# A change to a kernel

A Trainium2 kernel in Tile for eight cores. Each change is traced through the code before it is run; then its result is given, and at the end why.

## The inputs

From the reference program:

~~~python
D_MODEL = 2048
BATCH = 1
SEQ = 256
DEPTH = 2
HEAD_DIM = 128
ROPE_DIM = HEAD_DIM // 4
ROPE_THETA = 500000.0
A_Q_HEADS = 16
A_KV_HEADS = 4
IDX_HEADS = 16
IDX_DIM = 64
IDX_ROPE_DIM = IDX_DIM // 4
TOPK_MAX = 256
B_GROUPS = ((128, 1), (512, 4), (2048, 16))
B_Q_HEADS = 16
B_KV_HEADS = 4
D_FF = 4 * D_MODEL
Q_BLOCK = 128
EPS = 1e-6
N_A = DEPTH // 2
N_B = DEPTH - N_A
A_Q_W = A_Q_HEADS * HEAD_DIM
A_KV_W = A_KV_HEADS * HEAD_DIM
A_QI_W = IDX_HEADS * IDX_DIM
A_IN_W = A_Q_W + 2 * A_KV_W + A_QI_W + IDX_DIM + IDX_HEADS
A_SPLITS = (A_Q_W, A_Q_W + A_KV_W, A_Q_W + 2 * A_KV_W, A_Q_W + 2 * A_KV_W + A_QI_W,
            A_Q_W + 2 * A_KV_W + A_QI_W + IDX_DIM)
B_Q_W = len(B_GROUPS) * B_Q_HEADS * HEAD_DIM
B_KV_W = B_KV_HEADS * HEAD_DIM
B_OUT_W = B_Q_HEADS * HEAD_DIM
kernel_name = "yoco_dsa_dilated_hybrid"
_drawn_inputs = setup_float32
def setup_float32(seed: int = 0) -> dict:
    key = jax.random.key(0)
    ks = jax.random.split(key, 13)
    def w(k, shape):
        return jax.random.normal(k, shape, jnp.float32) * (shape[-2] ** -0.5)
    def gain(k, shape):
        return 1.0 + 0.01 * jax.random.normal(k, shape, jnp.float32)
    return {
        'x': jax.random.normal(ks[0], (BATCH, SEQ, D_MODEL), jnp.float32),
        'a_attn_norm': gain(ks[1], (N_A, D_MODEL)),
        'a_w_in': w(ks[2], (N_A, D_MODEL, A_IN_W)),
        'a_w_out': w(ks[3], (N_A, A_Q_W, D_MODEL)),
        'kv_norm': gain(ks[4], (D_MODEL,)),
        'w_kv': w(ks[5], (D_MODEL, 2 * B_KV_W)),
        'b_attn_norm': gain(ks[6], (N_B, D_MODEL)),
        'b_w_q': w(ks[7], (N_B, D_MODEL, B_Q_W)),
        'b_w_out': w(ks[8], (N_B, B_OUT_W, D_MODEL)),
        'mlp_norm': gain(ks[9], (DEPTH, D_MODEL)),
        'w_up': w(ks[10], (DEPTH, D_MODEL, D_FF)),
        'w_down': w(ks[11], (DEPTH, D_FF, D_MODEL)),
        'final_norm': gain(ks[12], (D_MODEL,)),
    }
def setup_float32(seed=0):
    import zlib
    import numpy as np
    out = dict(_drawn_inputs(seed))
    spreads = {}
    factors = {'kv_norm': 24.421, 'b_attn_norm': 27.425, 'mlp_norm': 4.87, 'final_norm': 34.055}
    for name, (base, spread) in spreads.items():
        noise = np.random.default_rng([zlib.crc32(name.encode()), seed]).standard_normal(out[name].shape)
        drawn = base * np.exp(spread * noise) if base else spread * noise
        out[name] = __import__('jax').numpy.asarray(drawn.astype(out[name].dtype))
    for name, factor in factors.items():
        out[name] = (out[name] * factor).astype(out[name].dtype)
    return out
def setup_inputs():
    return {k: jnp.asarray(v).astype(jnp.bfloat16) for k, v in setup_float32(0).items()}
~~~

## The kernel

This version passes the check below. Parts that the changes do not touch are left out, as marked.

~~~python
import numpy as np
import ml_dtypes
import concourse.bass as bass
from concourse import mybir
F32 = mybir.dt.float32
F16 = mybir.dt.float16
U16 = mybir.dt.uint16
BF16 = mybir.dt.bfloat16
ACT = mybir.ActivationFunctionType
ALU = mybir.AluOpType
AX = mybir.AxisListType.X
GROUPS = [list(range(8))]
AXES = ("core_a", "core_b", "hbm")
SCALE = 128.0 ** -0.5
EPS = 1e-6
NEG = -1e30
PW = 256
def input_shard_spec():
    return {
        "a_w_out": (None, None, AXES),
        "b_w_out": (None, None, AXES),
        "w_up": (None, None, AXES),
        "w_down": (None, AXES, None),
    }
def _rope(rot):
    inv = 500000.0 ** (-np.arange(0, rot, 2, dtype=np.float64) / rot)
    ang = np.arange(256, dtype=np.float64)[:, None] * inv[None]
    c, s = np.cos(ang), np.sin(ang)
    return np.concatenate([c, c], 1), np.concatenate([-s, s], 1)
# ... lines 30 to 53 left out
def kernel(tc, ins, outs):
    nc = tc.nc
    PE = nc.tensor
    DVE = nc.vector
    SC = nc.scalar
    POOL = nc.gpsimd
# ... lines 60 to 66 left out
    with ExitStack() as st:
        cp = st.enter_context(tc.sbuf_pool(name="cp", bufs=1))
        wp = st.enter_context(tc.sbuf_pool(name="wp", bufs=1))
        lp = st.enter_context(tc.sbuf_pool(name="lp", bufs=1))
        sp = st.enter_context(tc.sbuf_pool(name="sp", bufs=1))
        ap_ = st.enter_context(tc.sbuf_pool(name="ap", bufs=2))
        pacc = st.enter_context(tc.psum_pool(name="pacc", bufs=2))
        patt = st.enter_context(tc.psum_pool(name="patt", bufs=2))
        psm = st.enter_context(tc.psum_pool(name="psm", bufs=2))
        xt = [sp.tile([128, 2048], BF16, name=f"xt{t}", tag=f"y{t}") for t in range(2)]
# ... lines 77 to 79 left out
        cbf = cp.tile([128, 512 + 1152], BF16, name="cbf")
        nc.scalar.dma_start(out=cbf[:, 0:128], in_=cbf_d[:, 0:128])
        gld = cp.tile([16, 128], BF16, name="gld")
        nc.scalar.dma_start(out=gld[:, :], in_=ins["a_attn_norm"][0].rearrange("(k p) -> k p", p=128))
        c32 = cp.tile([128, 192], F32, name="c32")
        nc.scalar.dma_start(out=c32[:], in_=c32_d[:, :])
        nc.scalar.dma_start(out=cbf[:, 128:512], in_=cbf_d[:, 128:512])
        CI = c32[:, 0:32].rearrange("p (t c) -> p t c", t=2)
        SI = c32[:, 32:64].rearrange("p (t c) -> p t c", t=2)
        CH = c32[:, 64:128].rearrange("p (t c) -> p t c", t=2)
        SH = c32[:, 128:192].rearrange("p (t c) -> p t c", t=2)
        IBF = cbf[:, 0:128]
        CAUS = [cbf[:, 128:256], cbf[:, 256:512]]
        win = ins["a_w_in"][0].rearrange("(k p) c -> p k c", p=128)
        w1 = wp.tile([128, 16, 1024], BF16, name="w1", tag="w1")
        wix, wqa, woa = w1[:, :, 0:208], w1[:, :, 208:720], w1[:, :, 720:976]
        for k0 in (0, 4, 8, 12):
# ... lines 97 to 102 left out
        for k0 in range(0, 16, 2):
# ... lines 104 to 107 left out
        xsl = cp.tile([128, 2, 256], BF16, name="xsl")
        nc.sync.dma_start(out=xsl[:], in_=ins["x"][0].rearrange("(t p) c -> p t c", p=128)[:, :, bass.ds(pid * 256, 256)])
        gld2 = cp.tile([8, 128], BF16, name="gld2")
# ... lines 111 to 116 left out
        for k0 in range(0, 16, 4):
            ks = slice(k0, k0 + 4)
            nc.sync.dma_start(out=woa[:, ks, :], in_=ins["a_w_out"][0].rearrange("(k p) c -> p k c", p=128)[:, ks, :])
        def load_up(i):
            w = wp.tile([128, 16, 1024], BF16, name="wup", tag="wup")
            src = ins["w_up"][i].rearrange("(k p) c -> p k c", p=128)
            for c0 in (0, 512):
                for k0 in range(0, 16):
                    nc.sync.dma_start(out=w[:, k0, c0 : c0 + 512], in_=src[:, k0, c0 : c0 + 512])
            return w
        def load_dn(i):
            w = wp.tile([128, 8, 2048], BF16, name="wdn", tag="wdn")
            src = ins["w_down"][i].rearrange("(k p) c -> p k c", p=128)
            for c0 in range(0, 2048, 512):
                for k0 in range(0, 8):
                    nc.sync.dma_start(out=w[:, k0, c0 : c0 + 512], in_=src[:, k0, c0 : c0 + 512])
            return w
        wup0 = load_up(0)
        wdn0 = load_dn(0)
        nc.sync.dma_start(out=cbf[:, 512:], in_=cbf_d[:, 512:])
        MB = cbf[:, 512:]
        wob = wp.tile([128, 16, 256], BF16, name="wob")
        for k0 in range(0, 16, 4):
            ks = slice(k0, k0 + 4)
            nc.sync.dma_start(out=wob[:, ks, :], in_=ins["b_w_out"][0].rearrange("(k p) c -> p k c", p=128)[:, ks, :])
        gm = cp.tile([128, 128], F32, name="gm")
        nc.sync.dma_start(out=gm[:], in_=gm_d[:, :])
        GM = gm[:, :]
        selc = cp.tile([128, 8, 128], F16, name="selc")
        nc.sync.dma_start(out=selc[:], in_=selc_d[:, :].rearrange("p (c m) -> p c m", c=8))
        gfin = cp.tile([128, 256], BF16, name="gfin")
# ... lines 148 to 150 left out
        wqb = wp.tile([128, 16, 1024], BF16, name="wqb", tag="w1")
        bq = ins["b_w_q"][0].rearrange("(k p) (g c) -> p k g c", p=128, g=3)
        for k0 in range(0, 16, 4):
            ks = slice(k0, k0 + 4)
            for g in range(3):
                nc.sync.dma_start(out=wqb[:, ks, g * 256 : (g + 1) * 256], in_=bq[:, ks, g, bass.ds(pid * 256, 256)])
        wkv = ins["w_kv"].rearrange("(k p) c -> p k c", p=128)
        for k0 in range(0, 16, 4):
            ks = slice(k0, k0 + 4)
            nc.sync.dma_start(out=wqb[:, ks, 768:896], in_=wkv[:, ks, bass.ds(kvh * 128, 128)])
            nc.sync.dma_start(out=wqb[:, ks, 896:1024], in_=wkv[:, ks, bass.ds(kvh * 128 + 512, 128)])
        bufA = [lp.tile([128, 8, 512], F16, name=f"bufA{t}") for t in range(2)]
        idxl = [lp.tile([128, 8, 128 * (t + 1)], F32, name=f"idxl{t}") for t in range(2)]
# ... lines 164 to 166 left out
        bufC = [lp.tile([128, 8, 256], F16, name=f"bufC{t}") for t in range(2)]
        bufD = [b[:, :, 256:512] for b in bufA]
# ... lines 169 to 171 left out
        hresr = [lp.tile([128, 256], F16, name=f"hresr{t}") for t in range(2)]
        bufS = [lp.tile([128, 8, 2], F16, name=f"bufS{t}") for t in range(2)]
        shared = bufA + idxl + bufC + hresr + bufS
        mh = cp.tile([128, 1], F32, name="mh")
        POOL.memset(mh[:], -0.5)
        ONEt = cp.tile([128, 128], F32, name="one")
        POOL.memset(ONEt[:], 1.0)
        ONE = ONEt[:, :]
        cc = st.enter_context(tc.collective(replica_groups=GROUPS, shared_outs=[b[:] for b in shared], sems=40))
        sems = list(cc.sems)
        ET = mybir.EngineType
        st.enter_context(tc.manual_schedule(engines={ET.PE, ET.DVE, ET.Activation}))
        def send(dst, src, **pat):
            sem = sems.pop(0)
            inc = cc.remote_dma_broadcast_einops(dst, src, remote_sem=sem, **pat)
            return lambda: cc.wait_inc(sem, inc, acquire=[dst])
        I32t = cp.tile([128, 128], F32, name="I32")
        I16t = cp.tile([128, 128], F16, name="I16")
        I32, I16 = I32t[:, :], I16t[:, :]
        pg = psm.tile([128, 16], BF16, name="pg", tag="sm")
        PE.transpose(pg[:], gld[:, :], IBF[0:16, 0:16])
        gA = cp.tile([128, 16], F32, name="gA")
# ... lines 194 to 196 left out
        hown = cp.tile([128, 2, 256], F32, name="hown")
        def rstd_of(total):
            ms = ap_.tile([128, 1], F32, name="ms")
            DVE.tensor_scalar(ms[:], total, 1.0 / 2048, EPS, ALU.mult, ALU.add)
            r = ap_.tile([128, 1], F32, name="rstd", bufs=6)
            POOL.tensor_tensor(r[:], ms[:], mh[:], ALU.pow)
            return r
        def ss_total(ssv):
            tot = ap_.tile([128, 1], F32, name="tot")
            DVE.tensor_reduce(tot[:], ssv, mybir.AxisListType.XY, ALU.add)
            return rstd_of(tot[:])
        def xk(t, k, lo):
            o = (k % 2) * 256 + lo * 128
            return bufA[t][:, k // 2, o : o + 128]
        xv = [b[:].rearrange("p a (j l c) -> p (a j) l c", j=2, l=2) for b in bufA]
        def x_quarter(t, q):
            px = (pacc if q % 2 else psm).tile([128, 4, 128], BF16, name="px", tag="acc" if q % 2 else "sm")
            for i in range(4):
                k = q * 4 + i
                PE.transpose(px[:, i, :], xt[t][:, k * 128 : k * 128 + 128], IBF)
            xg = ap_.tile([128, 4, 128], F32, name="xg", tag="zr")
            DVE.tensor_tensor(xg[:], px[:], gA[:, q * 4 : q * 4 + 4, None].to_broadcast([128, 4, 128]), ALU.mult)
            hi = xv[t][:, q * 4 : q * 4 + 4, 0, :]
            SC.activation(hi, xg[:], ACT.Copy)
            eng = DVE if q % 2 else POOL
            eng.tensor_tensor(xv[t][:, q * 4 : q * 4 + 4, 1, :], xg[:], hi, ALU.subtract)
        def x_rstd(t):
            s2 = ap_.tile([128, 2], F32, name="s2")
            for h in range(2):
                junk = ap_.tile([128, 1024], BF16, name="junk", tag="zr")
                SC.activation(junk[:], xt[t][:, h * 1024 : h * 1024 + 1024], ACT.Square, accum_out=s2[:, h : h + 1])
            return ss_total(s2[:, None, :])
        kiT = cp.tile([128, 256], F32, name="kiT")
        def idx_mm(t, pi):
            n = 0
            for q in range(4):
                for lo in range(2):
                    for k in range(q * 4, q * 4 + 4):
                        PE.matmul(pi[:], lhsT=xk(t, k, lo), rhs=wix[:, k, :], start=n == 0, stop=n == 31)
                        n += 1
                yield
        def idx_rope(t, pi):
            ix = ap_.tile([128, 256], F32, name="ix", tag="sq")
            SC.activation(ix[:, 0:192], pi[:, 0:192], ACT.Copy, scale=rstdA[t][:, 0:1])
            SC.activation(ix[:, 192:256], pi[:, 128:192], ACT.Copy, scale=rstdA[t][:, 0:1])
            w2 = ap_.tile([128, 2], F32, name="w2")
            DVE.tensor_scalar(w2[:], pi[:, bass.ds(pid * 2 + 192, 2)], rstdA[t][:, 0:1], None, ALU.mult)
            hv = ix[:].rearrange("p (h c) -> p h c", h=4)
            a = ap_.tile([128, 4, 16], F32, name="ra")
            b = ap_.tile([128, 4, 16], F32, name="rb")
            DVE.tensor_tensor(a[:], hv[:, :, 0:16], CI[:, t, None, :].to_broadcast([128, 4, 16]), ALU.mult)
            DVE.tensor_tensor(b[:, :, 0:8], hv[:, :, 8:16], SI[:, t, None, 0:8].to_broadcast([128, 4, 8]), ALU.mult)
            DVE.tensor_tensor(b[:, :, 8:16], hv[:, :, 0:8], SI[:, t, None, 8:16].to_broadcast([128, 4, 8]), ALU.mult)
            DVE.tensor_tensor(hv[:, :, 0:16], a[:], b[:], ALU.add)
            return ix, w2
        def idx_score(t, ix, w2):
            K = 128 * (t + 1)
            pk = psm.tile([128, 2, 128], F32, name="pk", tag="sm")
            PE.transpose(pk[:, 0, :], ix[:, 128:256], I32)
            PE.transpose(pk[:, 1, :], ix[:, 0:128], I32)
            qiT = ap_.tile([128, 128], F32, name="qiT", tag="rbc")
            SC.activation(kiT[:, t * 128 : t * 128 + 128], pk[:, 0, :], ACT.Copy)
            DVE.tensor_copy(qiT[:], pk[:, 1, :])
            ps = []
            for h in range(2):
                pscore = patt.tile([128, 256], F32, name="pscore", tag="att")
                PE.matmul(pscore[:, 0:K], lhsT=qiT[h * 64 : h * 64 + 64, :], rhs=kiT[h * 64 : h * 64 + 64, 0:K], start=True, stop=True)
                ps.append(pscore)
            rl = ap_.tile([128, 256], F32, name="rl", tag="peB")
            SC.activation(rl[:, 0:K], ps[1][:, 0:K], ACT.Relu)
            pa = ap_.tile([128, 256], F32, name="pa", tag="pT")
            DVE.tensor_scalar(pa[:, 0:K], ps[0][:, 0:K], 0.0, w2[:, 0:1], ALU.max, ALU.mult)
            pay = sp.tile([128, 128 * (t + 1)], F32, name=f"payi{t}", tag=f"u{t}")
            DVE.scalar_tensor_tensor(pay[:], rl[:, 0:K], w2[:, 1:2], pa[:, 0:K], ALU.mult, ALU.add)
            return send(idxl[t][:, 0:8, :].bitcast(U16), pay[:].bitcast(U16), repeat="R p c -> S p R c")
        def rope_evac(pq, nh, t, rs, dst):
            cr = ap_.tile([128, 32], F32, name="cr")
            sr = ap_.tile([128, 32], F32, name="sr")
            DVE.tensor_scalar(cr[:], CH[:, t, :], rs[:, 0:1], None, ALU.mult)
            DVE.tensor_scalar(sr[:], SH[:, t, :], rs[:, 0:1], None, ALU.mult)
            a = ap_.tile([128, nh, 32], F32, name="qa", tag=f"qa{nh}")
            b = ap_.tile([128, nh, 32], F32, name="qb", tag=f"qb{nh}")
            yield
            SC.activation(dst, pq, ACT.Copy, scale=rs[:, 0:1])
            DVE.tensor_tensor(a[:], pq[:, :, 0:32], cr[:, None, :].to_broadcast([128, nh, 32]), ALU.mult)
            yield
            DVE.tensor_tensor(b[:, :, 0:16], pq[:, :, 16:32], sr[:, None, 0:16].to_broadcast([128, nh, 16]), ALU.mult)
            yield
            DVE.tensor_tensor(b[:, :, 16:32], pq[:, :, 0:16], sr[:, None, 16:32].to_broadcast([128, nh, 16]), ALU.mult)
            yield
            DVE.tensor_tensor(dst[:, :, 0:32], a[:], b[:], ALU.add)
            yield
        def run(*gens):
            gens = list(gens)
            while gens:
                for g in list(gens):
                    if next(g, gens) is gens:
                        gens.remove(g)
        def step(g, n):
            for _ in range(n):
                next(g, None)
        qkT = cp.tile([128, 3, 256], F16, name="qkT")
        vA = cp.tile([128, 2, 128], F16, name="vA")
        def qkvA_mm(t, pq, k0, k1):
            for k in range(k0, k1):
                PE.matmul(pq[:], lhsT=xk(t, k, 0), rhs=wqa[:, k, :], start=k == 0, stop=k == 15)
        def qkvA_evac(t, pq, qk):
            yield from rope_evac(pq[:, 0:384].rearrange("p (h c) -> p h c", h=3), 3, t, rstdA[t], qk[:])
            SC.activation(vA[:, t, :], pq[:, 384:512], ACT.Copy, scale=rstdA[t][:, 0:1])
        def qkvA_tr(t, qk):
            pt = psm.tile([128, 3, 128], F16, name="pt", tag="sm")
            for h in range(3):
                PE.transpose(pt[:, h, :], qk[:, h, :], I16)
            DVE.tensor_copy(qkT[:, :, t * 128 : t * 128 + 128], pt[:])
        def idx_reduce(t):
            K = 128 * (t + 1)
            pw = psm.tile([128, 256], F32, name="pw", tag="sm")
            PE.matmul(pw[:, 0:K], lhsT=IBF, rhs=CAUS[t], start=True, stop=False)
            for r in range(8):
                PE.matmul(pw[:, 0:K], lhsT=I32, rhs=idxl[t][:, r, :], start=False, stop=r == 7)
            return pw
        def topk(t, pw):
            K = 128 * (t + 1)
            work = ap_.tile([128, 256], F32, name="work")
            for r in range(8):
                m8 = ap_.tile([128, 8], F32, name="m8")
                src = work if r else pw
                DVE.max(m8[:], src[:, 0:K])
                yield
                DVE.match_replace(work[:, 0:K], m8[:], src[:, 0:K], -3e38)
                yield
            DVE.tensor_scalar(mk[t][:, 0:K], work[:, 0:K], -2e38, NEG, ALU.is_gt, ALU.mult)
            yield
        def softmax(psc, n, nh, den, p):
            mx = ap_.tile([128, 2], F32, name="mx", bufs=4)
            DVE.tensor_reduce(mx[:, 0:nh], psc, AX, ALU.max)
            nm = ap_.tile([128, 2], F32, name="nm", bufs=4)
            DVE.tensor_scalar(nm[:, 0:nh], mx[:, 0:nh], -SCALE, None, ALU.mult)
            for h in range(nh):
                SC.activation(p[:, h, :], psc[:, h, :], ACT.Exp, bias=nm[:, h : h + 1], scale=SCALE, accum_out=den[:, h : h + 1])
        def norm_T(t, h, plist, den, ppt):
            nk = t + 1
            rd = ap_.tile([128, 1], F32, name="rd", bufs=4)
            DVE.reciprocal(rd[:], den)
            dg = ap_.tile([128, 128], F16, name="dg", bufs=4)
            DVE.tensor_scalar(dg[:], I16, rd[:, 0:1], None, ALU.mult)
            for s in range(nk):
                for i, p in enumerate(plist):
                    PE.matmul(
                        ppt[:, s, h, :], lhsT=p[:, s * 128 : s * 128 + 128], rhs=dg[:],
                        start=i == 0, stop=i == len(plist) - 1,
                    )
        def attn_av(t, ppt, v, dst):
            nk = t + 1
            pT = ap_.tile([128, 2, 2, 128], F16, name="pT")
            SC.activation(pT[:, 0:nk], ppt[:, 0:nk], ACT.Copy)
            po = psm.tile([128, 2, 128], F32, name="po", tag="sm")
            for s in range(nk):
                PE.matmul(po[:].rearrange("p h q -> p (h q)"), lhsT=v[:, s, :], rhs=pT[:, s].rearrange("p h q -> p (h q)"), start=s == 0, stop=s == nk - 1)
            o16 = sp.tile([128, 256], F16, name=f"o16_{t}", tag=f"o16_{t}")
            DVE.tensor_copy(o16[:], po[:].rearrange("p h q -> p (h q)"))
            return send(dst[:], o16[:], repeat="R p c -> S p R c")
        def attnA_scores(t):
            K = 128 * (t + 1)
            psc = patt.tile([128, 2, 256], F32, name="psA", tag="att")
            for h in range(2):
                PE.matmul(psc[:, h, 0:K], lhsT=IBF, rhs=CAUS[t], start=h == 0, stop=False, skip_group_check=True)
            for h in range(2):
                PE.matmul(
                    psc[:, h, 0:K], lhsT=qkT[:, h, t * 128 : t * 128 + 128], rhs=qkT[:, 2, 0:K],
                    start=False, stop=False, skip_group_check=True,
                )
            return psc
        def attnA_soft(t, psc):
            K = 128 * (t + 1)
            for h in range(2):
                PE.matmul(psc[:, h, 0:K], lhsT=IBF, rhs=mk[t][:, 0:K], start=False, stop=h == 1, skip_group_check=True)
            den = ap_.tile([128, 2], F32, name="den")
            pe = ap_.tile([128, 2, 256], F16, name="peA", tag="peB")
            softmax(psc[:, :, 0:K], K, 2, den, pe[:, :, 0:K])
            return pe, den
        def attnA_pT(t, pe, den):
            ppt = psm.tile([128, 2, 2, 128], F32, name="ppt", tag="sm")
            for h in range(2):
                norm_T(t, h, [pe[:, h, :]], den[:, h : h + 1], ppt)
            return ppt
        def pre_gain(t, g):
            hg = ap_.tile([128, 2, 128], F32, name="hg", bufs=2)
            for j in range(2):
                SC.activation(hg[:, j, :], hown[:, j, t * 128 : t * 128 + 128], ACT.Copy, scale=g[:, j : j + 1])
            return hg
        def add_send(t, p, g, hg, nm):
            pay = sp.tile([128, 256], F16, name=f"pay{nm}{t}", tag=f"payT{t}")
            for j in range(2):
                DVE.scalar_tensor_tensor(pay[:, j * 128 : j * 128 + 128], p[:, j, :], g[:, j : j + 1], hg[:, j, :], ALU.mult, ALU.add)
            w = send(bufB[t], pay[:], repeat="R p c -> S p R c")
            hv = hown[:, :, t * 128 : t * 128 + 128]
            DVE.tensor_tensor(hv, p[:], hv, ALU.add)
            sq = ap_.tile([128, 2, 128], F32, name="sq")
            SC.activation(sq[:], hv, ACT.Square)
            def rest():
                ps = psm.tile([128, 1], F32, name="pss", tag="sm")
                for j in range(2):
                    PE.matmul(ps[:], lhsT=sq[:, j, :], rhs=ONE[:, 0:1], start=j == 0, stop=j == 1)
                ss = sp.tile([128, 1], F32, name=f"ss{nm}{t}", tag=f"ss{t}")
                DVE.tensor_copy(ss[:], ps[:])
                return send(bufS[t][:].bitcast(U16), ss[:].bitcast(U16), repeat="R p c -> S p R c")
            return w, rest
        def out_proj(t, w, src):
            po = pacc.tile([128, 2, 128], F32, name="pout", tag="acc")
            for j in range(2):
                for k in range(16):
                    PE.matmul(
                        po[:, j, :], lhsT=w[:, k, j * 128 : j * 128 + 128],
                        rhs=src[t][:, k // 2, (k % 2) * 128 : (k % 2) * 128 + 128], start=k == 0, stop=k == 15,
                    )
            return po
        def send_kv(t):
            pay = sp.tile([128, 256], F16, name=f"payk{t}", tag=f"payk{t}")
            for j in range(2):
                hv = hown[:, j, t * 128 : t * 128 + 128]
                if j == 0:
                    SC.activation(pay[:, 0:128], hv, ACT.Copy, scale=GKV[:, 0:1])
                else:
                    DVE.tensor_scalar(pay[:, 128:256], hv, GKV[:, 1:2], None, ALU.mult)
            return send(bufK[t], pay[:], repeat="R p c -> S p R c")
        def hk(buf, t, k):
            return buf[t][:, k // 2, (k % 2) * 128 : (k % 2) * 128 + 128]
        def mlp_up(t, w, u, sw):
            rb = ap_.tile([128, 128], F32, name="rbc")
            for b in range(2):
                pz = pacc.tile([128, 4, 128], F32, name="pz", tag="acc")
                for m in range(4):
                    mm = (b * 4 + m) * 128
                    for k in range(16):
                        PE.matmul(pz[:, m, :], lhsT=w[:, k, mm : mm + 128], rhs=hk(bufB, t, k), start=k == 0, stop=k == 15)
                    if b == 0 and m == 1:
                        sw()
                        r = ss_total(bufS[t][:].bitcast(F32))
                        dgr = ap_.tile([128, 128], F32, name="dgr")
                        DVE.tensor_scalar(dgr[:], I32, r[:, 0:1], None, ALU.mult)
                    if b == 0 and m == 2:
                        pr = psm.tile([128, 128], F32, name="pr", tag="sm")
                        PE.matmul(pr[:], lhsT=ONE, rhs=dgr[:], start=True, stop=True)
                        SC.activation(rb[:], pr[:], ACT.Copy)
                zr = ap_.tile([128, 4, 128], F32, name="zr")
                DVE.scalar_tensor_tensor(zr[:], pz[:], 0.0, rb[:, None, :].to_broadcast([128, 4, 128]), ALU.max, ALU.mult)
                SC.activation(u[:, b * 4 : b * 4 + 4, :], zr[:], ACT.Square)
                yield
        def mlp_down(t, w, u, dst):
            y = sp.tile([128, 16, 128], F16, name=f"y{t}", tag=f"y{t}")
            for b in range(4):
                py = pacc.tile([128, 4, 128], F32, name="py", tag="acc")
                for m in range(4):
                    mm = (b * 4 + m) * 128
                    for k in range(8):
                        PE.matmul(py[:, m, :], lhsT=w[:, k, mm : mm + 128], rhs=u[:, k, :], start=k == 0, stop=k == 7)
                if b % 2 == 0:
                    SC.activation(y[:, b * 4 : b * 4 + 4, :], py[:], ACT.Copy)
                else:
                    DVE.tensor_copy(y[:, b * 4 : b * 4 + 4, :], py[:])
            return send(dst[:], y[:].rearrange("p (s j) t -> p s (j t)", s=8), rearrange="R p S c -> S p R c")
        def reduce_y(t, buf):
            p = psm.tile([128, 2, 128], F32, name="pred", tag="sm")
            for r in range(8):
                PE.matmul(p[:].rearrange("p j t -> p (j t)"), lhsT=I16, rhs=buf[t][:, r, 0:256], start=r == 0, stop=r == 7)
            return p
        rstdA = [None, None]
        mk = [cp.tile([128, 256], BF16, name=f"mk{t}") for t in range(2)]
        for q in range(4):
            x_quarter(0, q)
        rstdA[0] = x_rstd(0)
        pi = [pacc.tile([128, 208], F32, name=f"pi{t}", tag="acc") for t in range(2)]
        for _ in idx_mm(0, pi[0]):
            pass
        for q in range(4):
            x_quarter(1, q)
        ir0 = idx_rope(0, pi[0])
        im1 = idx_mm(1, pi[1])
        step(im1, 2)
        iw0 = idx_score(0, *ir0)
        step(im1, 2)
        rstdA[1] = x_rstd(1)
        ir1 = idx_rope(1, pi[1])
        pq = [None, None]
        pq[0] = pacc.tile([128, 512], F32, name="pq0", tag="acc")
        iw0()
        pw0 = idx_reduce(0)
        tk0 = topk(0, pw0)
        step(tk0, 2)
        iw1 = idx_score(1, *ir1)
        qkvA_mm(0, pq[0], 0, 16)
        qk = [ap_.tile([128, 3, 128], F16, name=f"qk{t}", tag="qkB") for t in range(2)]
        step(tk0, 8)
        run(tk0, qkvA_evac(0, pq[0], qk[0]))
        qkvA_tr(0, qk[0])
        psA0 = attnA_scores(0)
        iw1()
        pw1 = idx_reduce(1)
        pe0, den0 = attnA_soft(0, psA0)
        tk1 = topk(1, pw1)
        step(tk1, 3)
        ppt0 = attnA_pT(0, pe0, den0)
        pq[1] = pacc.tile([128, 512], F32, name="pq1", tag="acc")
        qkvA_mm(1, pq[1], 0, 4)
        step(tk1, 2)
        oTw0 = attn_av(0, ppt0, vA, bufC[0])
        qkvA_mm(1, pq[1], 4, 16)
        px = psm.tile([128, 2, 2, 128], BF16, name="pxo", tag="sm")
# ... lines 506 to 509 left out
        pg2 = psm.tile([128, 8], BF16, name="pg2", tag="sm")
        PE.transpose(pg2[:], gld2[:, :], IBF[0:8, 0:8])
        gT = cp.tile([128, 8], F32, name="gT")
        SC.activation(gT[:], pg2[:], ACT.Copy)
        GKV, GB, GM0, GM1 = (gT[:, a : a + 2] for a in (0, 2, 4, 6))
        hg = [pre_gain(t, GM0) for t in range(2)]
        run(tk1, qkvA_evac(1, pq[1], qk[1]))
        qkvA_tr(1, qk[1])
        psA1 = attnA_scores(1)
# ... lines 519 to 521 left out
        pe1, den1 = attnA_soft(1, psA1)
        sw0 = rest0()
        ppt1 = attnA_pT(1, pe1, den1)
        oTw1 = attn_av(1, ppt1, vA, bufC[1])
        us = [sp.tile([128, 8, 128], F16, name=f"u{t}", tag=f"u{t}") for t in range(2)]
        hw0()
        up0 = mlp_up(0, wup0, us[0], sw0)
        next(up0)
# ... lines 530 to 532 left out
        step(up0, 2)
        sw1 = rest1()
        hgb = [pre_gain(t, GB) for t in range(2)]
        yw0 = mlp_down(0, wdn0, us[0], bufD[0])
        hw1()
        step(mlp_up(1, wup0, us[1], sw1), 3)
        yw0()
        pr = reduce_y(0, bufD)
        hb0, rest = add_send(0, pr, GB, hgb[0], "b")
        hk0 = send_kv(0)
        sb0 = rest()
        yw1 = mlp_down(1, wdn0, us[1], bufD[1])
        wup1 = load_up(1)
        wdn1 = load_dn(1)
        qT = cp.tile([128, 7, 256], F16, name="qT")
        vB = cp.tile([128, 2, 128], F16, name="vB")
        def qkvB_mm(t, b, qk):
            n = 384 if b < 2 else 256
            pq = pacc.tile([128, n], F32, name="pqB", tag="acc")
            rs = rsB[t]
            for k in range(16):
                l = hk(bufB, t, k) if b < 2 else hk(bufK, t, k)
                PE.matmul(pq[:], lhsT=l, rhs=wqb[:, k, b * 384 : b * 384 + n], start=k == 0, stop=k == 15)
            nh = 3 if b < 2 else 1
            run(rope_evac(pq[:, 0 : nh * 128].rearrange("p (h c) -> p h c", h=nh), nh, t, rs, qk[:, b * 3 : b * 3 + nh, :]))
            if b == 2:
                SC.activation(vB[:, t, :], pq[:, 128:256], ACT.Copy, scale=rs[:, 0:1])
        def qkvB_tr(t, qk):
            pt = psm.tile([128, 7, 128], F16, name="ptB", tag="sm")
            for h in range(7):
                PE.transpose(pt[:, h, :], qk[:, h, :], I16)
            DVE.tensor_copy(qT[:, :, t * 128 : t * 128 + 128], pt[:])
        def attnB_scores(t, h, den):
            K = 128 * (t + 1)
            mo = t * 384
            psc = patt.tile([128, 4, 256] if t else [128, 4, 128], F32, name="psB", tag="att")
            flat = psc[:].rearrange("p g k -> p (g k)")
            for c0 in range(0, 3 * K, 512):
                c1 = min(c0 + 512, 3 * K)
                PE.matmul(flat[:, c0:c1], lhsT=IBF, rhs=MB[:, mo + c0 : mo + c1], start=True, stop=False, skip_group_check=True)
            for g in range(3):
                PE.matmul(
                    psc[:, g, :], lhsT=qT[:, g * 2 + h, t * 128 : t * 128 + 128], rhs=qT[:, 6, 0:K],
                    start=False, stop=True, skip_group_check=True,
                )
            pe = ap_.tile([128, 3, 256], F16, name="peB")
            pv = pe[:].rearrange("p g k -> p (g k)")[:, 0 : 3 * K]
            softmax(flat[:, None, 0 : 3 * K], 3 * K, 1, den[:, h : h + 1], pv[:, None, :])
            return [pv[:, g * K : (g + 1) * K] for g in range(3)]
        def attnB_pT(t, pls, den):
            ppt = psm.tile([128, 2, 2, 128], F32, name="ppt", tag="sm")
            for h in range(2):
                norm_T(t, h, pls[h], den[:, h : h + 1], ppt)
            return ppt
# ... lines 587 to 590 left out
        qk = [ap_.tile([128, 7, 128], F16, name=f"qkB{t}", tag="qkB") for t in range(2)]
        qkvB_mm(0, 0, qk[0])
        qkvB_mm(0, 1, qk[0])
        yw1()
        pr = reduce_y(1, bufD)
        hb1, rest = add_send(1, pr, GB, hgb[1], "b")
        hk1 = send_kv(1)
        hk0()
        qkvB_mm(0, 2, qk[0])
        sb1 = rest()
        qkvB_tr(0, qk[0])
        den0 = ap_.tile([128, 2], F32, name="den")
        pls0 = [attnB_scores(0, h, den0) for h in range(2)]
        ppt0 = attnB_pT(0, pls0, den0)
        oTw0 = attn_av(0, ppt0, vB, bufC[0])
        hg = [pre_gain(t, GM1) for t in range(2)]
# ... lines 607 to 609 left out
        qkvB_mm(1, 0, qk[1])
        qkvB_mm(1, 1, qk[1])
        oTw0()
        po = out_proj(0, wob, bufC)
        hw0, rest = add_send(0, po, GM1, hg[0], "m1")
        hk1()
        qkvB_mm(1, 2, qk[1])
        sw0 = rest()
        qkvB_tr(1, qk[1])
        den1 = ap_.tile([128, 2], F32, name="den")
        pls1 = [attnB_scores(1, h, den1) for h in range(2)]
        us = [sp.tile([128, 8, 128], F16, name=f"u{t}", tag=f"u{t}") for t in range(2)]
        hw0()
        up0 = mlp_up(0, wup1, us[0], sw0)
        next(up0)
        ppt1 = attnB_pT(1, pls1, den1)
        oTw1 = attn_av(1, ppt1, vB, bufC[1])
        def send_res(t):
            h16 = ap_.tile([128, 2, 128], F16, name="h16", tag="dgr")
            DVE.tensor_copy(h16[:], hown[:, :, t * 128 : t * 128 + 128])
            ph = psm.tile([128, 2, 128], F16, name="ph", tag="sm")
            for j in range(2):
                PE.transpose(ph[:, j, :], h16[:, j, :], I16)
            hs = sp.tile([128, 256], F16, name=f"hs{t}")
            SC.activation(hs[:], ph[:].rearrange("p j c -> p (j c)"), ACT.Copy)
            return send(hresr[t][:], hs[:], rearrange="R (S a) c -> S (R a) c")
        def down_tok(t):
            y = sp.tile([128, 2048], F16, name=f"yf{t}", tag=f"y{t}")
            ws = []
            for b in range(4):
                py = pacc.tile([128, 512], F32, name="pyf", tag="acc")
                for k in range(8):
                    PE.matmul(py[:], lhsT=us[t][:, k, :], rhs=wdn1[:, k, b * 512 : b * 512 + 512], start=k == 0, stop=k == 7)
                if b % 2 == 0:
                    SC.activation(y[:, b * 512 : b * 512 + 512], py[:], ACT.Copy)
                else:
                    DVE.tensor_copy(y[:, b * 512 : b * 512 + 512], py[:])
                    cs = slice(b * 512 - 512, b * 512 + 512)
                    ws.append(send(bufE[t][:, cs], y[:, cs], rearrange="R (S a) c -> S (R a) c"))
                yield ws
        def final(t, ws):
            p = psm.tile([128, 256], F32, name="pfin", tag="sm")
# ... lines 652 to 656 left out
            sq = ap_.tile([128, 256], F32, name="sqf", tag="sq")
            sp1 = ap_.tile([128, 1], F32, name="sp1")
            SC.activation(sq[:], p[:], ACT.Square, accum_out=sp1[:, 0:1])
            p1 = psm.tile([128, 1], F32, name="p1", tag="sm")
            PE.matmul(p1[:], lhsT=GM, rhs=sp1[:, 0:1], start=True, stop=True)
            r = rstd_of(p1[:])
            fo = sp.tile([128, 256], BF16, name=f"fo{t}")
            DVE.scalar_tensor_tensor(fo[:], p[:], r[:, 0:1], gfin[:], ALU.mult, ALU.mult)
            return send(bufF[t][:], fo[:].rearrange_multi_partition("(c a) j -> c a j", c=8), repeat="R c a j -> S (R a) (c j)")
        step(up0, 2)
        hr0 = send_res(0)
        dn0 = down_tok(0)
# ... lines 669 to 671 left out
        hw1, rest = add_send(1, po, GM1, hg[1], "m1")
        next(dn0)
        sw1 = rest()
        hr1 = send_res(1)
        next(dn0)
        yw0 = next(dn0)
        hw1()
        step(mlp_up(1, wup1, us[1], sw1), 3)
        dn1 = down_tok(1)
# ... lines 681 to 685 left out
        yw1 = next(dn1)
# ... lines 687 to 693 left out
~~~

## The check

Each version is built for the chip and then run in the instruction-level simulator with its race detector on. The run must end, and the outputs must be finite and agree with the reference within bounds. A version can fail by a data race, a semaphore race, a deadlock, NaN or inf, wrong values, a read of memory that it has not written, or a refusal by the build. The simulator fills memory that was never written with NaN and refuses most reads of bytes that still belong to an earlier tile. Tile gives a tile its slot at its first write; tiles of one tag take their slots in the order in which the code first writes them, while other ready work may be reordered; a deadlock over slots is found when the kernel is built. The race detector takes semaphore waits and drains, with what follows from them, as order. Queue order serves between TensorE's matmuls and transposes, except in the row-tile case below; on another engine it does not order a compute instruction's write after an earlier compute instruction's read, whatever the distance. It also counts as data races, when nothing orders them, two engines on one PSUM bank and 32-partition quadrant, reads included; two matmuls from different row tiles of one tiling mode into one bank and quadrant; and two Pool instructions in which different Q7 cores both read or both write the same 16 partitions, the cores being counted from each operand's start partition. A wait on an engine's compute instruction covers its earlier compute instructions. Most reads of SBUF or PSUM bytes last written under another tensor's name are refused, padding included.

## Change 1, to the kernel above

~~~diff
--- before.py
+++ after.py
@@ -117,28 +117,24 @@
         for k0 in range(0, 16, 4):
             ks = slice(k0, k0 + 4)
             nc.sync.dma_start(out=woa[:, ks, :], in_=ins["a_w_out"][0].rearrange("(k p) c -> p k c", p=128)[:, ks, :])
-        def load_up(i):
+        def load_up(i, n):
             w = wp.tile([128, 16, 1024], BF16, name="wup", tag="wup")
             src = ins["w_up"][i].rearrange("(k p) c -> p k c", p=128)
-            for c0 in (0, 512):
+            for c0 in range(0, 1024, n):
                 for k0 in range(0, 16):
-                    nc.sync.dma_start(out=w[:, k0, c0 : c0 + 512], in_=src[:, k0, c0 : c0 + 512])
+                    nc.sync.dma_start(out=w[:, k0, c0 : c0 + n], in_=src[:, k0, c0 : c0 + n])
             return w
-        def load_dn(i):
+        def load_dn(i, n):
             w = wp.tile([128, 8, 2048], BF16, name="wdn", tag="wdn")
             src = ins["w_down"][i].rearrange("(k p) c -> p k c", p=128)
-            for c0 in range(0, 2048, 512):
+            for c0 in range(0, 2048, n):
                 for k0 in range(0, 8):
-                    nc.sync.dma_start(out=w[:, k0, c0 : c0 + 512], in_=src[:, k0, c0 : c0 + 512])
+                    nc.sync.dma_start(out=w[:, k0, c0 : c0 + n], in_=src[:, k0, c0 : c0 + n])
             return w
-        wup0 = load_up(0)
-        wdn0 = load_dn(0)
+        wup0 = load_up(0, 512)
+        wdn0 = load_dn(0, 512)
         nc.sync.dma_start(out=cbf[:, 512:], in_=cbf_d[:, 512:])
         MB = cbf[:, 512:]
-        wob = wp.tile([128, 16, 256], BF16, name="wob")
-        for k0 in range(0, 16, 4):
-            ks = slice(k0, k0 + 4)
-            nc.sync.dma_start(out=wob[:, ks, :], in_=ins["b_w_out"][0].rearrange("(k p) c -> p k c", p=128)[:, ks, :])
         gm = cp.tile([128, 128], F32, name="gm")
         nc.sync.dma_start(out=gm[:], in_=gm_d[:, :])
         GM = gm[:, :]
@@ -150,13 +146,13 @@
             nc.sync.dma_start(out=gfin[c * 16 : (c + 1) * 16, :], in_=fsrc[c : c + 1, :].to_broadcast([16, 256]))
         wqb = wp.tile([128, 16, 1024], BF16, name="wqb", tag="w1")
         bq = ins["b_w_q"][0].rearrange("(k p) (g c) -> p k g c", p=128, g=3)
-        for k0 in range(0, 16, 4):
-            ks = slice(k0, k0 + 4)
+        wkv = ins["w_kv"].rearrange("(k p) c -> p k c", p=128)
+        for k0 in range(0, 16, 2):
+            ks = slice(k0, k0 + 2)
             for g in range(3):
                 nc.sync.dma_start(out=wqb[:, ks, g * 256 : (g + 1) * 256], in_=bq[:, ks, g, bass.ds(pid * 256, 256)])
-        wkv = ins["w_kv"].rearrange("(k p) c -> p k c", p=128)
-        for k0 in range(0, 16, 4):
-            ks = slice(k0, k0 + 4)
+        for k0 in range(0, 16, 2):
+            ks = slice(k0, k0 + 2)
             nc.sync.dma_start(out=wqb[:, ks, 768:896], in_=wkv[:, ks, bass.ds(kvh * 128, 128)])
             nc.sync.dma_start(out=wqb[:, ks, 896:1024], in_=wkv[:, ks, bass.ds(kvh * 128 + 512, 128)])
         bufA = [lp.tile([128, 8, 512], F16, name=f"bufA{t}") for t in range(2)]
@@ -209,23 +205,22 @@
             o = (k % 2) * 256 + lo * 128
             return bufA[t][:, k // 2, o : o + 128]
         xv = [b[:].rearrange("p a (j l c) -> p (a j) l c", j=2, l=2) for b in bufA]
+        xgs = wp.tile([128, 4, 4, 128], F32, name="xgs", tag="wob")
         def x_quarter(t, q):
-            px = (pacc if q % 2 else psm).tile([128, 4, 128], BF16, name="px", tag="acc" if q % 2 else "sm")
+            px = (patt if q % 2 else psm).tile([128, 4, 128], BF16, name="px", tag="att" if q % 2 else "sm")
             for i in range(4):
                 k = q * 4 + i
                 PE.transpose(px[:, i, :], xt[t][:, k * 128 : k * 128 + 128], IBF)
-            xg = ap_.tile([128, 4, 128], F32, name="xg", tag="zr")
-            DVE.tensor_tensor(xg[:], px[:], gA[:, q * 4 : q * 4 + 4, None].to_broadcast([128, 4, 128]), ALU.mult)
+            xg = xgs[:, q]
+            DVE.tensor_tensor(xg, px[:], gA[:, q * 4 : q * 4 + 4, None].to_broadcast([128, 4, 128]), ALU.mult)
             hi = xv[t][:, q * 4 : q * 4 + 4, 0, :]
-            SC.activation(hi, xg[:], ACT.Copy)
+            SC.activation(hi, xg, ACT.Copy)
             eng = DVE if q % 2 else POOL
-            eng.tensor_tensor(xv[t][:, q * 4 : q * 4 + 4, 1, :], xg[:], hi, ALU.subtract)
-        def x_rstd(t):
-            s2 = ap_.tile([128, 2], F32, name="s2")
-            for h in range(2):
-                junk = ap_.tile([128, 1024], BF16, name="junk", tag="zr")
-                SC.activation(junk[:], xt[t][:, h * 1024 : h * 1024 + 1024], ACT.Square, accum_out=s2[:, h : h + 1])
-            return ss_total(s2[:, None, :])
+            eng.tensor_tensor(xv[t][:, q * 4 : q * 4 + 4, 1, :], xg, hi, ALU.subtract)
+        s2 = [cp.tile([128, 1, 2], F32, name=f"s2_{t}") for t in range(2)]
+        def x_ss(t, h):
+            junk = ap_.tile([128, 1024], BF16, name="junk", tag="zr")
+            SC.activation(junk[:], xt[t][:, h * 1024 : h * 1024 + 1024], ACT.Square, accum_out=s2[t][:, 0, h : h + 1])
         kiT = cp.tile([128, 256], F32, name="kiT")
         def idx_mm(t, pi):
             n = 0
@@ -308,22 +303,19 @@
             for h in range(3):
                 PE.transpose(pt[:, h, :], qk[:, h, :], I16)
             DVE.tensor_copy(qkT[:, :, t * 128 : t * 128 + 128], pt[:])
-        def idx_reduce(t):
-            K = 128 * (t + 1)
-            pw = psm.tile([128, 256], F32, name="pw", tag="sm")
-            PE.matmul(pw[:, 0:K], lhsT=IBF, rhs=CAUS[t], start=True, stop=False)
-            for r in range(8):
-                PE.matmul(pw[:, 0:K], lhsT=I32, rhs=idxl[t][:, r, :], start=False, stop=r == 7)
-            return pw
-        def topk(t, pw):
+        def topk(t):
             K = 128 * (t + 1)
             work = ap_.tile([128, 256], F32, name="work")
+            for c in range(0, K, 64):
+                DVE.tensor_reduce(work[:, c : c + 64], idxl[t][:, :, c : c + 64].rearrange("p r k -> p k r"), AX, ALU.add)
+                yield
+            DVE.tensor_tensor(work[:, 0:K], work[:, 0:K], CAUS[t], ALU.add)
+            yield
             for r in range(8):
                 m8 = ap_.tile([128, 8], F32, name="m8")
-                src = work if r else pw
-                DVE.max(m8[:], src[:, 0:K])
+                DVE.max(m8[:], work[:, 0:K])
                 yield
-                DVE.match_replace(work[:, 0:K], m8[:], src[:, 0:K], -3e38)
+                DVE.match_replace(work[:, 0:K], m8[:], work[:, 0:K], -3e38)
                 yield
             DVE.tensor_scalar(mk[t][:, 0:K], work[:, 0:K], -2e38, NEG, ALU.is_gt, ALU.mult)
             yield
@@ -439,11 +431,12 @@
                         pr = psm.tile([128, 128], F32, name="pr", tag="sm")
                         PE.matmul(pr[:], lhsT=ONE, rhs=dgr[:], start=True, stop=True)
                         SC.activation(rb[:], pr[:], ACT.Copy)
-                zr = ap_.tile([128, 4, 128], F32, name="zr")
-                DVE.scalar_tensor_tensor(zr[:], pz[:], 0.0, rb[:, None, :].to_broadcast([128, 4, 128]), ALU.max, ALU.mult)
-                SC.activation(u[:, b * 4 : b * 4 + 4, :], zr[:], ACT.Square)
-                yield
-        def mlp_down(t, w, u, dst):
+                    if m == 3:
+                        zr = ap_.tile([128, 4, 128], F32, name="zr")
+                        DVE.scalar_tensor_tensor(zr[:], pz[:], 0.0, rb[:, None, :].to_broadcast([128, 4, 128]), ALU.max, ALU.mult)
+                        SC.activation(u[:, b * 4 : b * 4 + 4, :], zr[:], ACT.Square)
+                    yield
+        def mlp_down(t, w, u, dst, ret):
             y = sp.tile([128, 16, 128], F16, name=f"y{t}", tag=f"y{t}")
             for b in range(4):
                 py = pacc.tile([128, 4, 128], F32, name="py", tag="acc")
@@ -451,57 +444,74 @@
                     mm = (b * 4 + m) * 128
                     for k in range(8):
                         PE.matmul(py[:, m, :], lhsT=w[:, k, mm : mm + 128], rhs=u[:, k, :], start=k == 0, stop=k == 7)
-                if b % 2 == 0:
-                    SC.activation(y[:, b * 4 : b * 4 + 4, :], py[:], ACT.Copy)
+                yb = y[:, b * 4 : b * 4 + 4, :]
+                if b == 3:
+                    SC.activation(yb[:, 0:2], py[:, 0:2], ACT.Copy)
+                    DVE.tensor_copy(yb[:, 2:4], py[:, 2:4])
+                    ret.append(send(dst[:], y[:].rearrange("p (s j) t -> p s (j t)", s=8), rearrange="R p S c -> S p R c"))
+                elif b % 2 == 0:
+                    SC.activation(yb, py[:], ACT.Copy)
                 else:
-                    DVE.tensor_copy(y[:, b * 4 : b * 4 + 4, :], py[:])
-            return send(dst[:], y[:].rearrange("p (s j) t -> p s (j t)", s=8), rearrange="R p S c -> S p R c")
+                    DVE.tensor_copy(yb, py[:])
+                yield
         def reduce_y(t, buf):
             p = psm.tile([128, 2, 128], F32, name="pred", tag="sm")
             for r in range(8):
                 PE.matmul(p[:].rearrange("p j t -> p (j t)"), lhsT=I16, rhs=buf[t][:, r, 0:256], start=r == 0, stop=r == 7)
             return p
+        wob = wp.tile([128, 16, 256], BF16, name="wob")
+        for k0 in range(0, 16, 4):
+            ks = slice(k0, k0 + 4)
+            nc.sync.dma_start(out=wob[:, ks, :], in_=ins["b_w_out"][0].rearrange("(k p) c -> p k c", p=128)[:, ks, :])
         rstdA = [None, None]
         mk = [cp.tile([128, 256], BF16, name=f"mk{t}") for t in range(2)]
+        pi = [pacc.tile([128, 208], F32, name=f"pi{t}", tag="acc") for t in range(2)]
+        im = [idx_mm(t, pi[t]) for t in range(2)]
+        x_ss(0, 0)
         for q in range(4):
             x_quarter(0, q)
-        rstdA[0] = x_rstd(0)
-        pi = [pacc.tile([128, 208], F32, name=f"pi{t}", tag="acc") for t in range(2)]
-        for _ in idx_mm(0, pi[0]):
-            pass
-        for q in range(4):
-            x_quarter(1, q)
+        x_ss(0, 1)
+        rstdA[0] = ss_total(s2[0][:])
+        step(im[0], 2)
+        x_quarter(1, 0)
+        x_quarter(1, 1)
+        step(im[0], 1)
+        x_quarter(1, 2)
+        step(im[0], 2)
         ir0 = idx_rope(0, pi[0])
-        im1 = idx_mm(1, pi[1])
-        step(im1, 2)
+        x_quarter(1, 3)
+        step(im[1], 2)
         iw0 = idx_score(0, *ir0)
-        step(im1, 2)
-        rstdA[1] = x_rstd(1)
+        for h in range(2):
+            x_ss(1, h)
+        rstdA[1] = ss_total(s2[1][:])
+        step(im[1], 3)
         ir1 = idx_rope(1, pi[1])
         pq = [None, None]
         pq[0] = pacc.tile([128, 512], F32, name="pq0", tag="acc")
+        qkvA_mm(0, pq[0], 0, 8)
         iw0()
-        pw0 = idx_reduce(0)
-        tk0 = topk(0, pw0)
-        step(tk0, 2)
+        tk0 = topk(0)
+        step(tk0, 4)
         iw1 = idx_score(1, *ir1)
-        qkvA_mm(0, pq[0], 0, 16)
+        qkvA_mm(0, pq[0], 8, 16)
         qk = [ap_.tile([128, 3, 128], F16, name=f"qk{t}", tag="qkB") for t in range(2)]
-        step(tk0, 8)
+        step(tk0, 10)
         run(tk0, qkvA_evac(0, pq[0], qk[0]))
         qkvA_tr(0, qk[0])
         psA0 = attnA_scores(0)
         iw1()
-        pw1 = idx_reduce(1)
+        tk1 = topk(1)
+        step(tk1, 1)
         pe0, den0 = attnA_soft(0, psA0)
-        tk1 = topk(1, pw1)
-        step(tk1, 3)
+        step(tk1, 2)
+        pq[1] = pacc.tile([128, 512], F32, name="pq1", tag="acc")
+        qkvA_mm(1, pq[1], 0, 8)
         ppt0 = attnA_pT(0, pe0, den0)
-        pq[1] = pacc.tile([128, 512], F32, name="pq1", tag="acc")
-        qkvA_mm(1, pq[1], 0, 4)
         step(tk1, 2)
+        qkvA_mm(1, pq[1], 8, 12)
         oTw0 = attn_av(0, ppt0, vA, bufC[0])
-        qkvA_mm(1, pq[1], 4, 16)
+        qkvA_mm(1, pq[1], 12, 16)
         px = psm.tile([128, 2, 2, 128], BF16, name="pxo", tag="sm")
         for t in range(2):
             for j in range(2):
@@ -513,37 +523,52 @@
         SC.activation(gT[:], pg2[:], ACT.Copy)
         GKV, GB, GM0, GM1 = (gT[:, a : a + 2] for a in (0, 2, 4, 6))
         hg = [pre_gain(t, GM0) for t in range(2)]
-        run(tk1, qkvA_evac(1, pq[1], qk[1]))
+        step(tk1, 4)
+        ev1 = qkvA_evac(1, pq[1], qk[1])
+        for _ in range(6):
+            step(tk1, 1)
+            step(ev1, 1)
         qkvA_tr(1, qk[1])
         psA1 = attnA_scores(1)
         oTw0()
         po = out_proj(0, woa, bufC)
         hw0, rest0 = add_send(0, po, GM0, hg[0], "m0")
-        pe1, den1 = attnA_soft(1, psA1)
+        step(tk1, 3)
         sw0 = rest0()
-        ppt1 = attnA_pT(1, pe1, den1)
-        oTw1 = attn_av(1, ppt1, vA, bufC[1])
+        step(tk1, 20)
         us = [sp.tile([128, 8, 128], F16, name=f"u{t}", tag=f"u{t}") for t in range(2)]
         hw0()
         up0 = mlp_up(0, wup0, us[0], sw0)
-        next(up0)
+        step(up0, 2)
+        pe1, den1 = attnA_soft(1, psA1)
+        step(up0, 2)
+        ppt1 = attnA_pT(1, pe1, den1)
+        step(up0, 1)
+        oTw1 = attn_av(1, ppt1, vA, bufC[1])
+        step(up0, 4)
+        yw = []
+        dn0 = mlp_down(0, wdn0, us[0], bufD[0], yw)
+        step(dn0, 1)
         oTw1()
         po = out_proj(1, woa, bufC)
         hw1, rest1 = add_send(1, po, GM0, hg[1], "m0")
-        step(up0, 2)
+        step(dn0, 1)
         sw1 = rest1()
         hgb = [pre_gain(t, GB) for t in range(2)]
-        yw0 = mlp_down(0, wdn0, us[0], bufD[0])
+        step(dn0, 3)
         hw1()
-        step(mlp_up(1, wup0, us[1], sw1), 3)
-        yw0()
+        step(mlp_up(1, wup0, us[1], sw1), 9)
+        yw[0]()
         pr = reduce_y(0, bufD)
         hb0, rest = add_send(0, pr, GB, hgb[0], "b")
+        dn1 = mlp_down(1, wdn0, us[1], bufD[1], yw)
+        step(dn1, 1)
+        sb0 = rest()
         hk0 = send_kv(0)
-        sb0 = rest()
-        yw1 = mlp_down(1, wdn0, us[1], bufD[1])
-        wup1 = load_up(1)
-        wdn1 = load_dn(1)
+        step(dn1, 4)
+        yw1 = yw[1]
+        wup1 = load_up(1, 256)
+        wdn1 = load_dn(1, 256)
         qT = cp.tile([128, 7, 256], F16, name="qT")
         vB = cp.tile([128, 2, 128], F16, name="vB")
         def qkvB_mm(t, b, qk):
@@ -551,12 +576,15 @@
             pq = pacc.tile([128, n], F32, name="pqB", tag="acc")
             rs = rsB[t]
             for k in range(16):
+                if k == 8:
+                    yield
                 l = hk(bufB, t, k) if b < 2 else hk(bufK, t, k)
                 PE.matmul(pq[:], lhsT=l, rhs=wqb[:, k, b * 384 : b * 384 + n], start=k == 0, stop=k == 15)
             nh = 3 if b < 2 else 1
             run(rope_evac(pq[:, 0 : nh * 128].rearrange("p (h c) -> p h c", h=nh), nh, t, rs, qk[:, b * 3 : b * 3 + nh, :]))
             if b == 2:
                 SC.activation(vB[:, t, :], pq[:, 128:256], ACT.Copy, scale=rs[:, 0:1])
+            yield
         def qkvB_tr(t, qk):
             pt = psm.tile([128, 7, 128], F16, name="ptB", tag="sm")
             for h in range(7):
@@ -589,31 +617,36 @@
         sb0()
         rsB[0] = ss_total(bufS[0][:].bitcast(F32))
         qk = [ap_.tile([128, 7, 128], F16, name=f"qkB{t}", tag="qkB") for t in range(2)]
-        qkvB_mm(0, 0, qk[0])
-        qkvB_mm(0, 1, qk[0])
+        g00, g01, g02 = [qkvB_mm(0, b, qk[0]) for b in range(3)]
+        g10, g11, g12 = [qkvB_mm(1, b, qk[1]) for b in range(3)]
+        step(g00, 2)
+        step(g01, 1)
         yw1()
         pr = reduce_y(1, bufD)
         hb1, rest = add_send(1, pr, GB, hgb[1], "b")
+        step(g01, 1)
+        sb1 = rest()
         hk1 = send_kv(1)
         hk0()
-        qkvB_mm(0, 2, qk[0])
-        sb1 = rest()
+        step(g02, 2)
         qkvB_tr(0, qk[0])
         den0 = ap_.tile([128, 2], F32, name="den")
         pls0 = [attnB_scores(0, h, den0) for h in range(2)]
-        ppt0 = attnB_pT(0, pls0, den0)
-        oTw0 = attn_av(0, ppt0, vB, bufC[0])
-        hg = [pre_gain(t, GM1) for t in range(2)]
         hb1()
         sb1()
         rsB[1] = ss_total(bufS[1][:].bitcast(F32))
-        qkvB_mm(1, 0, qk[1])
-        qkvB_mm(1, 1, qk[1])
+        step(g10, 1)
+        ppt0 = attnB_pT(0, pls0, den0)
+        step(g10, 1)
+        oTw0 = attn_av(0, ppt0, vB, bufC[0])
+        hg = [pre_gain(t, GM1) for t in range(2)]
+        step(g11, 2)
+        hk1()
+        step(g12, 1)
         oTw0()
         po = out_proj(0, wob, bufC)
         hw0, rest = add_send(0, po, GM1, hg[0], "m1")
-        hk1()
-        qkvB_mm(1, 2, qk[1])
+        step(g12, 1)
         sw0 = rest()
         qkvB_tr(1, qk[1])
         den1 = ap_.tile([128, 2], F32, name="den")
@@ -621,9 +654,11 @@
         us = [sp.tile([128, 8, 128], F16, name=f"u{t}", tag=f"u{t}") for t in range(2)]
         hw0()
         up0 = mlp_up(0, wup1, us[0], sw0)
-        next(up0)
+        step(up0, 3)
         ppt1 = attnB_pT(1, pls1, den1)
+        step(up0, 1)
         oTw1 = attn_av(1, ppt1, vB, bufC[1])
+        step(up0, 5)
         def send_res(t):
             h16 = ap_.tile([128, 2, 128], F16, name="h16", tag="dgr")
             DVE.tensor_copy(h16[:], hown[:, :, t * 128 : t * 128 + 128])
@@ -643,7 +678,8 @@
                 if b % 2 == 0:
                     SC.activation(y[:, b * 512 : b * 512 + 512], py[:], ACT.Copy)
                 else:
-                    DVE.tensor_copy(y[:, b * 512 : b * 512 + 512], py[:])
+                    SC.activation(y[:, b * 512 : b * 512 + 256], py[:, 0:256], ACT.Copy)
+                    DVE.tensor_copy(y[:, b * 512 + 256 : b * 512 + 512], py[:, 256:512])
                     cs = slice(b * 512 - 512, b * 512 + 512)
                     ws.append(send(bufE[t][:, cs], y[:, cs], rearrange="R (S a) c -> S (R a) c"))
                 yield ws
@@ -663,7 +699,6 @@
             fo = sp.tile([128, 256], BF16, name=f"fo{t}")
             DVE.scalar_tensor_tensor(fo[:], p[:], r[:, 0:1], gfin[:], ALU.mult, ALU.mult)
             return send(bufF[t][:], fo[:].rearrange_multi_partition("(c a) j -> c a j", c=8), repeat="R c a j -> S (R a) (c j)")
-        step(up0, 2)
         hr0 = send_res(0)
         dn0 = down_tok(0)
         next(dn0)
@@ -676,7 +711,7 @@
         next(dn0)
         yw0 = next(dn0)
         hw1()
-        step(mlp_up(1, wup1, us[1], sw1), 3)
+        step(mlp_up(1, wup1, us[1], sw1), 9)
         dn1 = down_tok(1)
         next(dn1)
         hr0()
~~~

### Trace

1. Hunks in diff order.
 - `load_up(i, n)`, `load_dn(i, n)`: DMA column width becomes an argument, tags `wup`, `wdn`. The early `wob` tile and its four loads are removed.
 - `wqb` loads go in k-steps of 2 instead of 4, tag `w1`.
 - New `xgs` in `wp`, `tag="wob"`. `px` for odd q moves from `pacc` to `patt`. `xg` is a slice of `xgs`. `s2` becomes two `cp` tiles, and `x_ss` replaces `x_rstd`.
 - `idx_reduce` is removed; `topk(t)` sums `idxl` on DVE.
 - `mlp_up` yields per m. `mlp_down` becomes a generator with `ret`, and its last evacuation is split.
 - `wob` is created and loaded just before `rstdA`. The phase A main line is reordered.
 - `qkvB_mm` becomes a generator and phase B is reordered. `down_tok` splits its odd evacuation between engines.

2. Loads. `range(0, 1024, 512)` gives 0 and 512, as before; with n=256 it gives 0, 256, 512, 768, covering 1024. `load_dn(1, 256)` covers 0..2047 in eight trips. For `wqb`, k0 = 0, 2, ..., 14 with `ks = slice(k0, k0+2)` covers 16 rows of k, and columns 0..767, 768..895 and 896..1023 are all written. Every byte is still covered.

3. Size of `xgs` against `wob`. `xgs` is 4*4*128*4 = 8192 bytes per partition; `wob` is 16*256*2 = 8192. Is the tag really shared? `wob` has no `tag=`, so it takes the default. The code shows that the default follows the `name=` string: `rb = ap_.tile([128, 128], F32, name="rbc")` is paired with `qiT` under `tag="rbc"`, and `pe = ap_.tile([128, 3, 256], F16, name="peB")` with `tag="peB"` elsewhere. Here the variable and the name are both `wob`, so either reading gives tag `wob`. Pool `wp` has `bufs=1`: one slot for two tiles.

4. Who takes that slot first? `xgs = wp.tile(...)` comes earlier in the text, but a slot goes to a tile at its first write. The first write of `xgs` is `DVE.tensor_tensor(xg, px[:], ...)` inside `x_quarter`, which runs only when called. The first call is `x_quarter(0, q)` in `for q in range(4)`, after `x_ss(0, 0)`. The first write of `wob` is `nc.sync.dma_start(out=wob[:, ks, :], ...)` in the loop just above `rstdA = [None, None]`, which executes at once while tracing. The code order is therefore: four `wob` DMAs, then `rstdA`, `mk`, `pi`, `im`, `x_ss(0, 0)`, then the first `xgs` write. No printed call of `x_quarter` precedes the loop, and the omitted lines that lie before `def x_quarter` cannot call it.

5. Can `wob` give the slot up before `xgs` needs it? Its readers are `out_proj(0, wob, bufC)` in phase B, and the second token tile's `out_proj` lies among the left-out lines of phase B. The first alone is enough. It comes after `oTw0()` and reads `bufC`, filled by `attn_av` from `ppt0`, built from `qT` in phase B. That comes from `bufB` and `bufK`, derived from `hown` after phase A.

6. Does phase A need `xgs`? `hi = xv[t][...]` receives `SC.activation(hi, xg, ACT.Copy)`, and the low half is `xg - hi`. `idx_mm(0, pi[0])` reads `xk(t, k, lo)` from `bufA`, and `qkvA_mm` reads the same. With no `xgs` write, `pi` and `pq` have no operands, so scores, attention A, `hown` and phase B wait. The cycle: `xgs` needs the slot of `wob`; the release of `wob` needs `out_proj`; `out_proj` needs results built on `xgs`.

7. Could the scheduler reorder to escape, writing `xgs` first because the DMA is slow? Tiles of one tag are first written in the code's order, so the `xgs` write may not pass the `wob` DMA. That DMA has no missing input, as it reads only `ins["b_w_out"]`, so it takes the free slot. PE, DVE and Activation are under `manual_schedule`, so the DVE write also holds the later DVE work behind it. Nothing opens the cycle.

8. Remaining places. PSUM `acc`: `pi0`, `pi1` take two slots; `pq0` is first written after `idx_rope(0, ...)` has read `pi0`, `pq1` after `idx_rope(1, ...)` has read `pi1`. `px` on `att` is finished within each quarter. `pscore` comes later, so order there is sound.

9. `step` counts. `idx_mm` yields 4 times; im[0] gets 2+1+2, im[1] 2+3, so all 32 matmuls issue before each rope. `topk(1)` yields 4+1+16+1 = 22; tk1 gets 1+2+2+4+6+3+20 = 38, so `mk[1]` is written before `attnA_soft(1, ...)`. `topk(0)` yields 2+1+16+1 = 20; 4+10 steps and then `run` finish it. `rope_evac` yields 5, and the sixth step of ev1 issues the `vA` write.

10. `mlp_up` yields 8; up0 gets 2+2+1+4 = 9 in phase A and 3+1+5 = 9 in phase B. `mlp_down` yields 4 with `ret.append` before the fourth; dn0 gets 1+1+3, dn1 1+4, so `yw[0]` and `yw[1]` exist when used. `qkvB_mm` yields twice, and every g is stepped twice; with g12 half done, `po` takes the second `acc` slot, and the rest of g12 frees the first.

11. New operands. `topk` reads `idxl` through `rearrange("p r k -> p k r")` with `AX`, an SBUF free-axis reduce, which is legal on VectorE. `work[:, 0:K]` is written in 64-column pieces: two for t=0, four for t=1, covering K before the add of `CAUS[t]`. The wait on `idxl` is still `iw0()` or `iw1()` ahead of `topk`. The split `py` evacuation puts ScalarE and VectorE on the same bank; the Trainium skill's PSUM page says that simultaneous reads collide, and its Tile counterpart serialises same-bank pairs, so a dependency orders them.

12. Correction to the end of step 11: the serialising of same-bank pairs rests on Tile's bank tracker, which covers two engines within a tensor; `py` is one tensor, so the closure holds.

13. Weighing. The slot cycle on tag `wob` needs no particular timing; it is present in every schedule that keeps the first writes in code order, and it is met when the kernel is built, ahead of any simulated access. The remaining counts and operands closed. The forecast is a deadlock found in the build, with `xgs` waiting for the slot that `wob` holds.

Verdict before the run: it deadlocks (chance of passing: 5 in 100).

### Result

The version deadlocked.

~~~text
concourse.bass_interp.DeadlockException: Deadlock detected!
Tile wqb_262 (needed by I-263, InstDMACopy from kernel.py::153) is waiting for a slot of tag 'w1' of pool 'wp' (bufs=1); all of that tag's slots are held by w1_136.
Tile xgs_331 (needed by I-353, InstTensorTensor from kernel.py::215) is waiting for a slot of tag 'wob' of pool 'wp' (bufs=1); all of that tag's slots are held by wob_337.
Tile wup_1474 (needed by I-1475, InstDMACopy from kernel.py::125) is waiting for a slot of tag 'wup' (without tag= or offset=, a tile's tag is its name) of pool 'wp' (bufs=1); all of that tag's slots are held by wup_182.
Tile wdn_1539 (needed by I-1540, InstDMACopy from kernel.py::132) is waiting for a slot of tag 'wdn' (without tag= or offset=, a tile's tag is its name) of pool 'wp' (bufs=1); all of that tag's slots are held by wdn_215.
If the tiles on a line above must be live at the same time, raise bufs= for their tag or give some of them another tag.
Core 0, ins I-264, InstDMACopy from kernel.py::153 deadlocked waiting for instruction I-263, InstDMACopy from kernel.py::153 to start in instruction I-264
Core 0, ins I-265, InstDMACopy from kernel.py::153 deadlocked waiting for instruction I-264, InstDMACopy from kernel.py::153 to start in instruction I-265
Core 0, ins I-273, InstDMACopy from kernel.py::153 deadlocked waiting for instruction I-272, InstDMACopy from kernels/tile_own_9
~~~

## Trying a fix

Steps 4 to 7 found this fault. In the message's second line, `xgs_331`, needed by I-353, waits for tag `wob` of pool `wp` (bufs=1), held by `wob_337`. The `w1`, `wup` and `wdn` lines follow from it. The four `wob` loads must follow `x_quarter(1, 3)`.

~~~diff
--- before.py
+++ after.py
@@ -460,8 +460,4 @@
                 PE.matmul(p[:].rearrange("p j t -> p (j t)"), lhsT=I16, rhs=buf[t][:, r, 0:256], start=r == 0, stop=r == 7)
             return p
-        wob = wp.tile([128, 16, 256], BF16, name="wob")
-        for k0 in range(0, 16, 4):
-            ks = slice(k0, k0 + 4)
-            nc.sync.dma_start(out=wob[:, ks, :], in_=ins["b_w_out"][0].rearrange("(k p) c -> p k c", p=128)[:, ks, :])
         rstdA = [None, None]
         mk = [cp.tile([128, 256], BF16, name=f"mk{t}") for t in range(2)]
@@ -481,4 +477,8 @@
         ir0 = idx_rope(0, pi[0])
         x_quarter(1, 3)
+        wob = wp.tile([128, 16, 256], BF16, name="wob")
+        for k0 in range(0, 16, 4):
+            ks = slice(k0, k0 + 4)
+            nc.sync.dma_start(out=wob[:, ks, :], in_=ins["b_w_out"][0].rearrange("(k p) c -> p k c", p=128)[:, ks, :])
         step(im[1], 2)
         iw0 = idx_score(0, *ir0)
~~~

All eight `x_quarter` calls now precede the first `wob` write, so `xgs` takes the slot first and releases it after its last subtract, which needs nothing from `wob`. The 8192 bytes per partition stay shared, and `wob` is complete before `out_proj(0, wob, bufC)`. The deadlock may have hidden a fault in the reordered phases, such as remote writes over views defined in left-out lines; the printed counts and slots close, so passing is likely. Chance of passing: 85 in 100.

The patched version passed the check.

The run confirms that the reordered first writes build and pass all checks; the patched version was not run on a chip. The patch cures the fault and keeps the shared slot. It gives up loading `wob` before or during the `x_quarter` calls. "The message's second line" is its third, the second tile line. "Must follow `x_quarter(1, 3)`" is too strict: while the tag is shared, the code order needs only that the first `wob` load come after the first write of `xgs`, in `x_quarter(0, 0)`. The load then waits for the release of `xgs` wherever the later calls stand, just as the `wqb` loads in the kernel that passes are written ahead of the matmuls that read `w1`. The forecast's "views defined in left-out lines" guesses at unprinted code.

## Why change 1 failed

The rule comes from the check's description: a tile gets its slot at its first write, and the first writes of one tag follow code order. The position of the `tile()` call decides nothing.

Before the change `wob` had a slot to itself, and `xg` took its space from `ap_` under `zr`, so the early loads held nothing that phase A needed.

On a chip. The build stops while the instructions are being ordered, so no program exists and nothing reaches a chip.

The trace in hindsight. The forecast was right. Steps 4 to 7 decided it and hold. The recounts hold: 8192 bytes for each tile, 38 steps against 22 yields for `tk1`, 9 steps against 8 for `up0`. The message settles the doubt about the default tag in step 3, and the deadlock settles the one about reordering in step 7. Step 5's remark on the second `out_proj` rested on left-out lines, but the printed first call suffices. The trace named no second fault, and the run of the patched version showed none.

To carry over. When a change puts two tiles, such as scratch and later weights, under one tag with a single slot, compare where each tile is first written, not where `tile()` is called, and check that the tile written first can be released without results of the other.
